# Scheduling of the second mLSTM half, the mixed activation tiles for the gate groups, and the plan of group -6

A Trainium2 kernel in Tile, reviewed for correctness before it was run.

## The reference

~~~python
import math
import jax, jax.numpy as jnp
from jax import lax
import numpy as np
D_MODEL = 4096
BATCH = 1
SEQ = 256
DEPTH = 1
MIX_WIDTH = D_MODEL
ML_HEADS = 8
ML_DV = MIX_WIDTH // 2 // ML_HEADS
ML_DQK = ML_DV // 2
ML_WIDTH = ML_HEADS * ML_DV
ML_QK_WIDTH = ML_HEADS * ML_DQK
ML_CHUNK = 64
ML_CONV = 4
NSA_HEADS = 16
NSA_HD = (MIX_WIDTH - ML_WIDTH) // NSA_HEADS
NSA_GROUPS = 4
NSA_HPG = NSA_HEADS // NSA_GROUPS
NSA_WIDTH = NSA_HEADS * NSA_HD
NSA_KV_WIDTH = NSA_GROUPS * NSA_HD
CMP_STRIDE = 16
CMP_LEN = 2 * CMP_STRIDE
CMP_HIDDEN = 2 * NSA_HD
SEL_LEN = 64
SEL_TOPK = 16
SEL_QBLOCK = 64
WIN = 512
WIN_QBLOCK = 128
N_BRANCH = 3
REL_BUCKETS = 32
REL_MAX_DIST = 128
PLE_DIM = 256
EPS = 1e-6
NEG_INF = -1e30
FORCE_SCORE = 1e4
IN_SPLITS = (ML_QK_WIDTH, ML_QK_WIDTH, ML_WIDTH, ML_WIDTH, ML_WIDTH, ML_HEADS, ML_HEADS,
             NSA_WIDTH, NSA_KV_WIDTH, NSA_KV_WIDTH, NSA_KV_WIDTH, NSA_KV_WIDTH,
             NSA_KV_WIDTH, NSA_KV_WIDTH, NSA_HEADS * N_BRANCH, NSA_WIDTH)
IN_WIDTH = sum(IN_SPLITS)
kernel_name = 'hymba_mlstm_nsa_block'
def _split(u, widths):
    offs = np.cumsum(widths)[:-1].tolist()
    return jnp.split(u, offs, axis=-1)
def _rmsnorm(x, w):
    xf = x.astype(jnp.float32)
    y = xf * lax.rsqrt(jnp.mean(xf * xf, axis=-1, keepdims=True) + EPS)
    return (y * w.astype(jnp.float32)).astype(x.dtype)
def _causal_conv(x, w):
    K, S = w.shape[0], x.shape[1]
    xp = jnp.pad(x, ((0, 0), (K - 1, 0), (0, 0)))
    return sum(xp[:, j:j + S] * w[j] for j in range(K))
def _rel_bucket(dist):
    n = jnp.maximum(dist, 0)
    max_exact = REL_BUCKETS // 2
    nf = jnp.maximum(n, 1).astype(jnp.float32)
    large = max_exact + (jnp.log(nf / max_exact) / math.log(REL_MAX_DIST / max_exact)
                         * (REL_BUCKETS - max_exact)).astype(jnp.int32)
    large = jnp.minimum(large, REL_BUCKETS - 1)
    return jnp.where(n < max_exact, n, large)
def _masked_softmax(scores, mask):
    s = jnp.where(mask, scores, NEG_INF)
    return jnp.where(mask, jax.nn.softmax(s, axis=-1), 0.0)
def _mlstm(q, k, v, log_i, log_f):
    B, S, NH, _ = q.shape
    nc = S // ML_CHUNK
    def to_chunks(a):
        a = a.astype(jnp.float32).reshape((B, nc, ML_CHUNK) + a.shape[2:])
        return jnp.swapaxes(jnp.moveaxis(a, 1, 0), 2, 3)
    tril = jnp.tril(jnp.ones((ML_CHUNK, ML_CHUNK), dtype=bool))
    def step(carry, xs):
        C, n, m = carry
        qc, kc, vc, li, lf = xs
        b = jnp.cumsum(lf, axis=-1)
        D = jnp.where(tril, b[..., :, None] - b[..., None, :] + li[..., None, :], -jnp.inf)
        a = b + m[..., None]
        m_t = jnp.maximum(a, jnp.max(D, axis=-1))
        Dw = jnp.exp(D - m_t[..., None])
        inter = jnp.exp(a - m_t)
        sc = jnp.einsum('bhtd,bhsd->bhts', qc, kc) * Dw
        num = inter[..., None] * jnp.einsum('bhtd,bhdv->bhtv', qc, C) + jnp.einsum('bhts,bhsv->bhtv', sc, vc)
        den = inter * jnp.einsum('bhtd,bhd->bht', qc, n) + jnp.sum(sc, axis=-1)
        h = num / jnp.maximum(jnp.abs(den), jnp.exp(-m_t))[..., None]
        bL = b[..., -1]
        w = bL[..., None] - b + li
        m_new = jnp.maximum(bL + m, jnp.max(w, axis=-1))
        wk = jnp.exp(w - m_new[..., None])
        decay = jnp.exp(bL + m - m_new)
        C_new = decay[..., None, None] * C + jnp.einsum('bhs,bhsd,bhsv->bhdv', wk, kc, vc)
        n_new = decay[..., None] * n + jnp.einsum('bhs,bhsd->bhd', wk, kc)
        return (C_new, n_new, m_new), h
    init = (jnp.zeros((B, NH, ML_DQK, ML_DV), jnp.float32),
            jnp.zeros((B, NH, ML_DQK), jnp.float32),
            jnp.zeros((B, NH), jnp.float32))
    _, h = lax.scan(step, init, (to_chunks(q), to_chunks(k), to_chunks(v),
                                 to_chunks(log_i), to_chunks(log_f)))
    h = jnp.moveaxis(jnp.swapaxes(h, 2, 3), 0, 1)
    return h.reshape(B, S, NH, ML_DV)
def _compress(x, pe, w1, w2):
    B, S, G, hd = x.shape
    seg = x.reshape(B, S // CMP_STRIDE, CMP_STRIDE, G, hd)
    blk = jnp.concatenate([seg[:, :-1], seg[:, 1:]], axis=2) + pe[:, None, :]
    blk = jnp.moveaxis(blk, 2, 3).reshape(B, -1, G, CMP_LEN * hd)
    return jax.nn.silu(blk @ w1) @ w2
def _nsa(q, kc, vc, ks, vs, kwin, vwin, g, q_norm_w, k_norm_w,
         pe_k, pe_v, k_w1, k_w2, v_w1, v_w2, rel_bias):
    B, S = q.shape[:2]
    G, Hg, hd = NSA_GROUPS, NSA_HPG, NSA_HD
    scale = hd ** -0.5
    t = jnp.arange(S)
    qg = _rmsnorm(q.reshape(B, S, G, Hg, hd), q_norm_w)
    kcmp = _rmsnorm(_compress(kc.reshape(B, S, G, hd), pe_k, k_w1, k_w2), k_norm_w[0])
    vcmp = _compress(vc.reshape(B, S, G, hd), pe_v, v_w1, v_w2)
    n_cmp = S // CMP_STRIDE - 1
    cmp_start = jnp.arange(n_cmp) * CMP_STRIDE
    dist_c = t[:, None] - (cmp_start + CMP_LEN - 1)[None, :]
    bias_c = rel_bias[_rel_bucket(dist_c)].reshape(S, n_cmp, G, Hg).transpose(2, 3, 0, 1)
    sc = jnp.einsum('bsghd,bcgd->bghsc', qg, kcmp).astype(jnp.float32) * scale + bias_c.astype(jnp.float32)
    p_c = _masked_softmax(sc, dist_c >= 0)
    o_c = jnp.einsum('bghsc,bcgd->bsghd', p_c.astype(vcmp.dtype), vcmp)
    n_sel = S // SEL_LEN
    sel_start = jnp.arange(n_sel) * SEL_LEN
    overlap = ((cmp_start[:, None] < sel_start[None, :] + SEL_LEN)
               & (cmp_start[:, None] + CMP_LEN > sel_start[None, :])).astype(jnp.float32)
    imp = jnp.einsum('bghsc,cn->bgsn', p_c, overlap)
    cur = (t // SEL_LEN)[:, None]
    blk_i = jnp.arange(n_sel)[None, :]
    forced = (blk_i == 0) | (blk_i == cur) | (blk_i == cur - 1)
    imp = jnp.where(forced, FORCE_SCORE, imp)
    imp = jnp.where(blk_i > cur, NEG_INF, imp)
    k_top = min(SEL_TOPK, n_sel)
    _, idx = lax.top_k(imp, k_top)
    ks_b = _rmsnorm(ks.reshape(B, n_sel, SEL_LEN, G, hd), k_norm_w[1]).transpose(0, 3, 1, 2, 4)
    vs_b = vs.reshape(B, n_sel, SEL_LEN, G, hd).transpose(0, 3, 1, 2, 4)
    nqb = S // SEL_QBLOCK
    q_blocks = jnp.moveaxis(qg.reshape(B, nqb, SEL_QBLOCK, G, Hg, hd), 1, 0)
    idx_blocks = idx.reshape(B, G, nqb, SEL_QBLOCK, k_top).transpose(2, 0, 1, 3, 4)
    t_blocks = t.reshape(nqb, SEL_QBLOCK)
    tbl = rel_bias.reshape(REL_BUCKETS, G, Hg).transpose(1, 0, 2)
    bi = jnp.arange(B)[:, None, None, None]
    gi = jnp.arange(G)[None, :, None, None]
    n_keys = k_top * SEL_LEN
    def sel_block(args):
        qb, ib, tb = args
        kg = ks_b[bi, gi, ib].reshape(B, G, SEL_QBLOCK, n_keys, hd)
        vg = vs_b[bi, gi, ib].reshape(B, G, SEL_QBLOCK, n_keys, hd)
        pos = (ib[..., None] * SEL_LEN + jnp.arange(SEL_LEN)).reshape(B, G, SEL_QBLOCK, n_keys)
        dist = tb[:, None] - pos
        bias = jnp.moveaxis(tbl[gi, _rel_bucket(dist)], -1, 2)
        s = jnp.einsum('bqghd,bgqkd->bghqk', qb, kg).astype(jnp.float32) * scale + bias.astype(jnp.float32)
        pr = _masked_softmax(s, (dist >= 0)[:, :, None])
        return jnp.einsum('bghqk,bgqkd->bqghd', pr.astype(vg.dtype), vg)
    o_s = lax.map(sel_block, (q_blocks, idx_blocks, t_blocks))
    o_s = jnp.moveaxis(o_s, 0, 1).reshape(B, S, G, Hg, hd)
    nwb = S // WIN_QBLOCK
    n_back = WIN // WIN_QBLOCK
    def band(a):
        ap = jnp.pad(a, ((0, 0), (WIN, 0), (0, 0), (0, 0))).reshape(B, nwb + n_back, WIN_QBLOCK, G, hd)
        return jnp.concatenate([ap[:, j:j + nwb] for j in range(n_back + 1)], axis=2)
    kwb = band(_rmsnorm(kwin.reshape(B, S, G, hd), k_norm_w[2]))
    vwb = band(vwin.reshape(B, S, G, hd))
    qw = qg.reshape(B, nwb, WIN_QBLOCK, G, Hg, hd)
    kw_len = (n_back + 1) * WIN_QBLOCK
    qi = jnp.arange(WIN_QBLOCK)
    ki = jnp.arange(kw_len)
    dist_w = qi[:, None] + WIN - ki[None, :]
    k_abs = jnp.arange(nwb)[:, None, None] * WIN_QBLOCK - WIN + ki[None, None, :]
    mask_w = (dist_w >= 0) & (dist_w < WIN) & (k_abs >= 0)
    bias_w = rel_bias[_rel_bucket(dist_w)].reshape(WIN_QBLOCK, kw_len, G, Hg).transpose(2, 3, 0, 1)
    s = jnp.einsum('bnqghd,bnkgd->bnghqk', qw, kwb).astype(jnp.float32) * scale + bias_w.astype(jnp.float32)
    pr = _masked_softmax(s, mask_w[None, :, None, None])
    o_w = jnp.einsum('bnghqk,bnkgd->bnqghd', pr.astype(vwb.dtype), vwb).reshape(B, S, G, Hg, hd)
    gs = jax.nn.sigmoid(g.reshape(B, S, G, Hg, N_BRANCH))
    o = gs[..., 0:1] * o_c + gs[..., 1:2] * o_s + gs[..., 2:3] * o_w
    return o.reshape(B, S, NSA_WIDTH)
def setup_inputs(seed: int = 0) -> dict:
    key = jax.random.key(seed)
    ks = jax.random.split(key, 20)
    L = DEPTH
    def nrm(k, shape, s):
        return s * jax.random.normal(k, shape, jnp.float32)
    return {
        'x': nrm(ks[0], (BATCH, SEQ, D_MODEL), 1.0),
        'p': nrm(ks[1], (DEPTH, BATCH, SEQ, PLE_DIM), 1.0),
        'norm_w': 1.0 + nrm(ks[2], (L, D_MODEL), 0.05),
        'w_in': nrm(ks[3], (L, D_MODEL, IN_WIDTH), D_MODEL ** -0.5),
        'ml_conv_w': nrm(ks[4], (L, ML_CONV, 2 * ML_QK_WIDTH), ML_CONV ** -0.5),
        'ml_i_bias': nrm(ks[5], (L, ML_HEADS), 0.1),
        'ml_f_bias': 3.0 + nrm(ks[6], (L, ML_HEADS), 0.5),
        'ml_head_norm_w': 1.0 + nrm(ks[7], (L, ML_HEADS, ML_DV), 0.05),
        'nsa_q_norm_w': 1.0 + nrm(ks[8], (L, NSA_HD), 0.05),
        'nsa_k_norm_w': 1.0 + nrm(ks[9], (L, N_BRANCH, NSA_HD), 0.05),
        'cmp_pe_k': nrm(ks[10], (L, CMP_LEN, NSA_HD), 0.1),
        'cmp_pe_v': nrm(ks[11], (L, CMP_LEN, NSA_HD), 0.1),
        'cmp_k_w1': nrm(ks[12], (L, CMP_LEN * NSA_HD, CMP_HIDDEN), (CMP_LEN * NSA_HD) ** -0.5),
        'cmp_k_w2': nrm(ks[13], (L, CMP_HIDDEN, NSA_HD), CMP_HIDDEN ** -0.5),
        'cmp_v_w1': nrm(ks[14], (L, CMP_LEN * NSA_HD, CMP_HIDDEN), (CMP_LEN * NSA_HD) ** -0.5),
        'cmp_v_w2': nrm(ks[15], (L, CMP_HIDDEN, NSA_HD), CMP_HIDDEN ** -0.5),
        'rel_bias': nrm(ks[16], (REL_BUCKETS, NSA_HEADS), 0.5),
        'w_out': nrm(ks[17], (L, MIX_WIDTH, D_MODEL), MIX_WIDTH ** -0.5),
        'ple_proj': nrm(ks[18], (L, PLE_DIM, D_MODEL), PLE_DIM ** -0.5),
        'ple_gate': nrm(ks[19], (L, D_MODEL, D_MODEL), D_MODEL ** -0.5),
    }
def reference(x, p, norm_w, w_in, ml_conv_w, ml_i_bias, ml_f_bias, ml_head_norm_w,
              nsa_q_norm_w, nsa_k_norm_w, cmp_pe_k, cmp_pe_v, cmp_k_w1, cmp_k_w2,
              cmp_v_w1, cmp_v_w2, rel_bias, w_out, ple_proj, ple_gate):
    B, S, _ = x.shape
    for layer in range(DEPTH):
        h = _rmsnorm(x, norm_w[layer])
        u = h @ w_in[layer]
        (ml_q, ml_k, ml_v, ml_o, ml_z, ml_i, ml_f,
         ns_q, ns_kc, ns_vc, ns_ks, ns_vs, ns_kw, ns_vw, ns_g, ns_z) = _split(u, IN_SPLITS)
        qk = jax.nn.silu(_causal_conv(jnp.concatenate([ml_q, ml_k], axis=-1), ml_conv_w[layer]))
        mq, mk = jnp.split(qk, 2, axis=-1)
        mq = mq.reshape(B, S, ML_HEADS, ML_DQK)
        mk = mk.reshape(B, S, ML_HEADS, ML_DQK) * (ML_DQK ** -0.5)
        mv = ml_v.reshape(B, S, ML_HEADS, ML_DV)
        log_i = (ml_i + ml_i_bias[layer]).astype(jnp.float32)
        log_f = jax.nn.log_sigmoid((ml_f + ml_f_bias[layer]).astype(jnp.float32))
        hm = _rmsnorm(_mlstm(mq, mk, mv, log_i, log_f).astype(x.dtype), ml_head_norm_w[layer])
        y_ml = hm.reshape(B, S, ML_WIDTH) * jax.nn.sigmoid(ml_o) * jax.nn.silu(ml_z)
        y_ns = _nsa(ns_q, ns_kc, ns_vc, ns_ks, ns_vs, ns_kw, ns_vw, ns_g,
                    nsa_q_norm_w[layer], nsa_k_norm_w[layer], cmp_pe_k[layer], cmp_pe_v[layer],
                    cmp_k_w1[layer], cmp_k_w2[layer], cmp_v_w1[layer], cmp_v_w2[layer],
                    rel_bias) * jax.nn.silu(ns_z)
        x = x + jnp.concatenate([y_ml, y_ns], axis=-1) @ w_out[layer]
        x = x + jax.nn.sigmoid(x @ ple_gate[layer]) * (p[layer] @ ple_proj[layer])
    return x
_drawn_inputs = setup_inputs
def setup_inputs(seed=0):
    import zlib
    import numpy as np
    out = dict(_drawn_inputs(seed))
    spreads = {}
    factors = {'ml_i_bias': 64.0,
     'ml_head_norm_w': 5.669,
     'nsa_q_norm_w': 8.0,
     'nsa_k_norm_w': 8.0,
     'cmp_pe_k': 8.0,
     'cmp_pe_v': 5.381,
     'rel_bias': 6.063}
    for name, (base, spread) in spreads.items():
        noise = np.random.default_rng([zlib.crc32(name.encode()), seed]).standard_normal(out[name].shape)
        drawn = base * np.exp(spread * noise) if base else spread * noise
        out[name] = __import__('jax').numpy.asarray(drawn.astype(out[name].dtype))
    for name, factor in factors.items():
        out[name] = (out[name] * factor).astype(out[name].dtype)
    return out
~~~

## The kernel before

This version passed the check below.

Parts that the change does not touch are left out, as marked.

~~~python
from collections import deque
from contextlib import ExitStack
import numpy as np
import concourse.bass as bass
import concourse.tile as tile
from concourse import mybir
from concourse._compat import with_exitstack
from concourse.masks import make_identity
F32 = mybir.dt.float32
F32R = mybir.dt.float32r
AF = mybir.ActivationFunctionType
OP = mybir.AluOpType
AX = mybir.AxisListType
S = 256
D = 4096
EPS = 1e-6
NEG = -1e30
NCMP = 15
HD = 128
COLS = {"kc": 10256, "vc": 10768, "ks": 11280, "vs": 11792, "kw": 12304, "vw": 12816}
COLS.update({f"nq{i}": 8208 + 512 * i for i in range(4)})
COLS.update({f"mq{i}": 512 * i for i in range(2)})
COLS.update({f"mk{i}": 1024 + 512 * i for i in range(2)})
COLS.update({f"mv{i}": 2048 + 512 * i for i in range(4)})
GATES = [("nz", 0), ("nz", 1), ("mz", 0), ("mo", 0), ("mz", 1), ("mo", 1)]
GATE0 = {"nz": 13376, "mz": 6144, "mo": 4096}
EARLY = {-9: ("vs", "vw"), -8: ("mv0", "mv1"), -7: ("ks", "kw")}
ORDER = ["kc", "vc", "small", -9, -8, -7,
         "nq0", "nq1", "nq2", "nq3", "mq0", "mk0", "mq1", "mk1", "mv2", "mv3"]
WIDE = [n for n in ORDER if n != "small" and n not in EARLY]
LOOK = 3
XN = (16, 19, 22, 25)
RAWB = 6
HALVES = slice(0, 256), slice(256, 512)
def cols(m, j):
    return m[:, :, 256 * j:256 * j + 256]
def stream(m, j, c=slice(0, 512)):
    return m[:, :, 256 * j + c.start // 2:256 * j + c.stop // 2].rearrange("p h b -> p b h")
MIXED = (3, 5, 7, 9, 11, 13)
LATE = (7, 9, 11)
MORE = 1
def _plan(head, mixed, between, tail):
    p = [("C", k) for k in head]
    for m, k in zip(mixed, between):
        ms = m if isinstance(m, tuple) else (m,)
        p += [("a", x) for x in ms] + [("C", k)] + [("c", x) for x in ms]
    return p + [("C", k) for k in tail]
PROJ = [("p", 0), ("p", 1)]
FULL = _plan((0,), (3, 5, 7, (9, 11), 13, 1), (2, 4, 6, 8, 10, 12), (14, 15))
SIX = _plan((0, 1), MIXED, (2, 4, 6, 8, 10, 12), (14, 15))
SHIFT = _plan((0,), MIXED, (1, 2, 4, 6, 8, 10), (12, 14, 15))
PLANS = {g: FULL for g in (-4, -3, -2, 1, 2)}
PLANS[-5] = SIX
PLANS[-9] = PLANS[-7] = SIX
PLANS[-8] = _plan((0, 1, 2, 3, 4, 5), (7, 9, 11, 13), (6, 8, 10, 12), (14, 15))
CMP_AT = range(2, 12, 3)
PLANS[-6] = _plan((0, 1, 2, 3, 4, 5, 6, 8), (7, 9, 11), (10, 12, 13), (14, 15))
PLANS[-1] = PLANS[3] = SHIFT
PLANS[0] = _plan((0, 1, 2, 3, 4, 5, 6, 7), (9, 11, 13), (8, 10, 12), (14, 15))
PLANS[4] = PLANS[0][:8] + PROJ + PLANS[0][8:]
PLANS.update({g: _plan((0,), (), (), ()) + PROJ + _plan((1,), MIXED, (2, 4, 6, 8, 10, 12), (14, 15)) for g in (5, 6, 7)})
class Acc:
    def __init__(self, n):
        self.n, self.i, self.t = n, 0, None
@with_exitstack
def hymba_block(ctx: ExitStack, tc: tile.TileContext, a, out: bass.AP):
    nc = tc.nc
    MM = nc.tensor.matmul
    cp = ctx.enter_context(tc.tile_pool(name="consts", bufs=1))
    sm_ = ctx.enter_context(tc.tile_pool(name="smalls", bufs=1))
    wk = ctx.enter_context(tc.tile_pool(name="work", bufs=1))
    psp = ctx.enter_context(tc.tile_pool(name="psum", bufs=1, space=bass.MemoryType.PSUM))
    drp = ctx.enter_context(tc.tile_pool(name="dram", bufs=1, space=bass.MemoryType.DRAM))
    ctx.enter_context(tc.manual_schedule())
    def bank(bset, i, shape):
        if bset:
            return side(i, shape)
        return psp.tile(shape, F32, tag=f"mm{i // 2}", name=f"mm{i // 2}", bufs=2)
    def side(i, shape):
        return psp.tile(shape, F32, tag=f"sd{i}", name=f"sd{i}")
    def utile(shape):
        return wk.tile(shape, F32, tag="u", name="u", bufs=3)
    def sqtile(shape):
        return wk.tile(shape, F32, tag="sq", name="sq")
    def stile(shape):
        return wk.tile(shape, F32, tag="s", name="s", bufs=3)
    def pttile(shape):
        return wk.tile(shape, F32, tag="pt", name="pt", bufs=2)
    def small(shape, tag, bufs=2):
        return sm_.tile(shape, F32, tag=tag, name=tag, bufs=bufs)
    tables = deque()
    def const(name, shape):
        t = cp.tile(shape, F32, name=name + "_c")
        tables.append(lambda: nc.sync.dma_start(t, a[name]))
        return t
    pad = sm_.tile([128, 16], F32, name="pad")
    nw = cp.tile([128, 32], F32, name="nw")
    nc.scalar.dma_start(nw, a["nw"])
    rel33 = stile([33, 16])
    nc.vector.memset(rel33, NEG)
    nc.scalar.dma_start(rel33[0:32, :], a["rel"])
    oh = wk.tile([33, 912], F32R, tag="sq", name="oh")
    nc.gpsimd.dma_start(oh[:, 0:864], a["onehot"])
    warm = utile([128, 512])
    nc.vector.memset(warm, 0.0)
# ... lines 106 to 109 left out
    idn = cp.tile([128, 128], F32, name="idn")
    make_identity(nc, idn)
    epst = cp.tile([128, 1], F32, name="epst")
    nc.gpsimd.memset(epst, EPS)
    ones = cp.tile([8, 128], F32, name="ones")
# ... lines 115 to 124 left out
    w2 = wk.tile([128, 4, 128], F32, tag="w2", name="w2")
    tables.append(lambda: nc.sync.dma_start(w2, a["w2"]))
    rt = cp.tile([128, 2], F32, name="rt")
    cw = cp.tile([128, 3], F32, name="cw")
    biasc = cp.tile([128, 23, 16], F32, name="biasc")
    nc.gpsimd.memset(biasc[:, 15:23], NEG)
    gi = cp.tile([128, 2, 64], F32, name="gi")
    sg = cp.tile([128, 2, 48], F32, name="sg")
    kct = cp.tile([128, 4, NCMP], F32, name="kct")
    vcmp = wk.tile([128, 4, 128], F32, tag="vcmp", name="vcmp")
    mrow = cp.tile([8, 256], F32, name="mrow")
    gt = cp.tile([128, 3, 8], F32, name="gt")
    em = cp.tile([128, 2, 8], F32, name="em")
    hss = cp.tile([128, 2, 8], F32, name="hss")
    rr = cp.tile([128, 2, 8], F32, name="rr")
    mrow_d = drp.tile([8, 256], F32, name="mrow_d")
    rext_d = drp.tile([16, 384], F32, name="rext_d")
    fifo, urgent, third = deque(), deque(), deque()
    behind = deque()
    done = set()
    def step(queues=None):
        for queue in queues or (urgent, fifo, third):
            if queues is None and queue is fifo and fifo:
                step([third])
            while queue:
                try:
                    next(queue[0])
# ... lines 152 to 155 left out
    def require(flag):
        n = 0
        while flag not in done:
            n += 1
            assert step() and n < 10000, flag
    def rsqrt(dst, src, n):
        nc.scalar.activation(dst, src, AF.Sqrt, scale=1.0 / n, bias=epst[0:dst.shape[0]])
# ... lines 163 to 169 left out
    def t_rms():
        ssq = small([128, 2, 4], "ssq")
        for j in range(4):
            while f"xn{j}" not in done:
                yield
            for t in range(2):
                nc.scalar.activation(nat[j][:, t], nat[j][:, t], AF.Square, accum_out=ssq[:, t, j:j + 1])
                if (j, t) == (3, 1):
                    urgent.append(t_mix((7, 9, 11, 13), "e", "e"))
                yield
        ss = small([128, 2], "ss")
# ... lines 181 to 216 left out
    def t_c(ps, flag, kv):
# ... lines 218 to 220 left out
        ct = wk.tile([128, 4, 256], F32, tag="qt", name="ct", bufs=2)
# ... lines 222 to 229 left out
    def t_xp():
        for q in range(4):
            if q % 2 == 0:
                held["xq"] = wk.tile([128, 2, 8, 120], F32, tag=f"nat{q // 2}", name="xq")
# ... lines 234 to 249 left out
            cb[kp] = new
        done.add("moved")
    def t_small_evac(ps, flag, st):
        nc.vector.tensor_copy(st, ps[0][:, 0:256])
        done.add(flag)
        yield
    def t_small(st):
        while "own-9" not in done:
            yield
        p = side(0, [128, 2, 64])
        for t in range(2):
            MM(p[:, t, :], st[:, t * 128:(t + 1) * 128], fold, start=True, stop=True)
        yield
        for t in range(2):
            scaled(gi[:, t], p[:, t], t, t == 0)
        yield
        nc.scalar.activation(sg, gi[:, :, 16:64], AF.Sigmoid)
        yield
        p = side(0, [8, 2, 256])
        for t in range(2):
            for k in range(2):
                nc.tensor.transpose(p[:, k, t * 128:(t + 1) * 128], gi[:, t, 8 * k:8 * k + 8], idn)
        yield
        rows = sqtile([8, 4, 256])
        li, xf, na, ft = (rows[:, k] for k in range(4))
        nc.scalar.activation(li, p[:, 0], AF.Identity, bias=gb[:, 0:1])
        nc.scalar.activation(xf, p[:, 1], AF.Identity, bias=gb[:, 1:2])
        nc.vector.scalar_tensor_tensor(na, xf, -1.0, xf, op0=OP.mult, op1=OP.min)
        nc.vector.tensor_scalar_min(xf, xf, 0.0)
        yield
        nc.scalar.activation(na, na, AF.Exp)
        nc.scalar.activation(na, na, AF.Ln, bias=1.0)
        yield
        nc.vector.tensor_sub(xf, xf, na)
        for t in range(2):
            c = slice(t * 128, (t + 1) * 128)
            nc.vector.tensor_tensor_scan(ft[:, c], ones, xf[:, c], 0.0, OP.mult, OP.add)
        yield
        nc.vector.tensor_sub(li, li, ft)
        nc.vector.tensor_tensor_scan(mrow[:, 0:128], li[:, 0:128], li[:, 0:128], 0.0, OP.max, OP.max)
        c0 = small([8, 1], "c0", 1)
        nc.vector.tensor_add(c0, ft[:, 127:128], mrow[:, 127:128])
        nc.vector.tensor_tensor_scan(mrow[:, 128:256], li[:, 128:256], li[:, 128:256], c0, OP.max, OP.max)
        yield
        gx = na[:, 0:128]
        nc.vector.tensor_scalar(gx, li[:, 0:128], ft[:, 127:128], None, op0=OP.add)
        nc.vector.tensor_add(ft, ft, mrow)
        nc.gpsimd.dma_start(mrow_d, mrow)
        yield
        p = side(1, [128, 5, 8])
        for i, src in enumerate((li[:, 0:128], gx, li[:, 128:256], ft[:, 0:128], ft[:, 128:256])):
            nc.tensor.transpose(p[:, i, :], src, idn[0:8, 0:8])
        yield
        nc.vector.tensor_copy(gt, p[:, 0:3, :])
        nc.scalar.activation(em, p[:, 3:5, :], AF.Exp, scale=-1.0)
        done.add("small")
        yield
    def normed(u):
        sq = sqtile([128, 8, 128])
        v = u.rearrange("p t (h d) -> p (t h) d", d=128)
        nc.scalar.activation(sq, v, AF.Square)
        yield
        ss = small([128, 8], "ss8")
        nc.vector.tensor_reduce(ss, sq, axis=AX.X, op=OP.add)
        yield
        nc.scalar.activation(ss, ss, AF.Sqrt, scale=1.0 / HD, bias=epst)
        yield
        nc.vector.reciprocal(ss, ss)
        nc.vector.tensor_tensor(v, v, ss[:, :, None].to_broadcast([128, 8, 128]), op=OP.mult)
        yield
    def t_k(u, br):
        if br == 0:
            for i, n in enumerate(("kh", "kl")):
                held[n] = wk.tile([128, 4, 2, 256], F32R, tag=f"nat{i}", name=n)
        kh, kl = held["kh"], held["kl"]
        yield from normed(u)
        pp = [transposed(u, 0), transposed(u, 1)]
        yield
        c = cw[:, br + 1:br + 2]
        for t in range(2):
            r = slice(t * 128, (t + 1) * 128)
            nc.scalar.activation(kh[:, :, br, r], pp[t], AF.Copy, scale=c)
            nc.vector.scalar_tensor_tensor(kl[:, :, br, r], pp[t], c, kh[:, :, br, r], op0=OP.mult, op1=OP.subtract)
        yield
    def t_cmp1(ps):
        hs = held["hs"] = pttile([128, 256])
        for kv in range(2):
            r = slice(64 * kv, 64 * kv + 60)
            nc.scalar.activation(hs[r], ps[r], AF.Silu)
        done.add("cmp1")
        yield
    def t_cmp2():
        hs = held["hs"]
        hp = wk.tile([128, 2, 4, 128], F32, tag="qt", name="hp", bufs=2)
        nc.gpsimd.memset(hp, 0.0)
        yield
        pp = [side(2, [128, 2, 60]), side(3, [128, 2, 60])]
# ... lines 347 to 383 left out
    def t_evac(ps, flag):
        held[flag] = evac_u(ps, flag)
        unread.append(flag)
        yield
    def t_nq(flag, g):
# ... lines 389 to 393 left out
        qh, ql = (wk.tile([128, 4, 256], F32R, tag="qt", name=n, bufs=2) for n in ("qh", "ql"))
# ... lines 395 to 403 left out
        def load_tb(h):
            tb[h] = wk.tile([128, 256], F32, tag="tb", name="tb", bufs=3)
# ... lines 406 to 410 left out
        yield
        while "cmp" not in done:
            yield
        pc = side(0, [128, 8, NCMP])
# ... lines 415 to 456 left out
        def scores(i):
# ... lines 458 to 464 left out
            MM(psd[i], qh[:, h, r], kl2, start=False, stop=True)
            if t == 0 and h + 2 < 4:
                load_tb(h + 2)
        def bias_max(i):
# ... lines 469 to 497 left out
        def pv(i):
            h, t = units[i]
            for b in range(2):
                for s in range(t + 1):
                    MM(o[t][:, h, :], ptb[i][:, b, s, :], v[:, s, b, g * 128:(g + 1) * 128],
                       start=False, stop=(i == 6 + t and b == 1 and s == t))
        def at(f, i):
            if 0 <= i < 8:
                f(i)
        for i in range(11):
# ... lines 508 to 517 left out
            if i < 8:
                behind.append(lambda i=i: (coef(i), scale(i)))
            yield
        if g % 2 == 0:
            nat[2 + g // 2] = wk.tile([128, 2, 1024], F32, tag=f"nat{2 + g // 2}", name=f"y{2 + g // 2}")
# ... lines 523 to 527 left out
    def t_mqk(flag, k, j):
# ... lines 529 to 545 left out
        r = wk.tile([128, 4, 256], F32, tag="qt", name="mqk", bufs=2)
# ... lines 547 to 549 left out
    def new_mv(i):
        mv = wk.tile([128, 2176], F32, tag="ab"[i], name="mv")
# ... lines 552 to 561 left out
    def t_mlstm(j):
        q, k, v = held["m0"], held["m1"], held[f"mv{j}"]
        mbs = {}
        def load_m(hl):
            mbs[hl] = wk.tile([128, 2, 128], F32, tag="tb", name="mb", bufs=3)
            nc.gpsimd.dma_start(mbs[hl], bass.AP(tensor=mrow_d.tensor, offset=mrow_d.offset + (4 * j + hl) * 256,
                                                 ap=[[0, 128], [1, 256]]))
        for hl in range(2):
            load_m(hl)
        y = nat[j] = wk.tile([128, 2, 1024], F32, tag=f"nat{j}", name=f"y{j}")
        yield
        st = [{} for _ in range(4)]
        def scores(hl):
            ps = st[hl]["ps"] = side(hl % 2, [128, 3, 128])
            MM(ps[:, 0:2, :].rearrange("p a b -> p (a b)"), k[:, hl, 0:128], q[:, hl, :], start=True, stop=True)
            MM(ps[:, 2, :], k[:, hl, 128:256], q[:, hl, 128:256], start=True, stop=True)
        def decay(hl):
            h, mb = 4 * j + hl, mbs.pop(hl)
            if hl + 2 < 4:
                load_m(hl + 2)
            w = st[hl]["w"] = stile([128, 3, 128])
            tm = st[hl]["tm"] = stile([128, 2, 128])
            nc.vector.tensor_tensor(tm, mb, future[:, None, :].to_broadcast([128, 2, 128]), op=OP.add)
            nc.scalar.activation(w[:, 1], mb[:, 1], AF.Exp, bias=gt[:, 1, h:h + 1], scale=-1.0)
        def decay2(hl):
            h, w, tm = 4 * j + hl, st[hl]["w"], st[hl]["tm"]
            nc.scalar.activation(w[:, 0], tm[:, 0], AF.Exp, bias=gt[:, 0, h:h + 1], scale=-1.0)
            nc.scalar.activation(w[:, 2], tm[:, 1], AF.Exp, bias=gt[:, 2, h:h + 1], scale=-1.0)
        def weigh(hl):
            sc = st[hl]["sc"] = pttile([128, 3, 128])
            nc.vector.scalar_tensor_tensor(sc, st[hl]["ps"], 128 ** -0.5, st[hl]["w"], op0=OP.mult, op1=OP.mult)
        def values(hl):
            sc = st[hl]["sc"]
            n = st[hl]["n"] = [side(2, [128, 257]), side(3, [128, 257])]
            MM(n[0], sc[:, 0], v[:, 0, hl, :], start=True, stop=True)
            MM(n[1], sc[:, 1], v[:, 0, hl, :], start=True, stop=False)
            MM(n[1], sc[:, 2], v[:, 1, hl, :], start=False, stop=True)
        def normal(hl):
            h, n = 4 * j + hl, st[hl]["n"]
            dn = small([128, 2], "dn")
            for t in range(2):
                den = n[t][:, 256:257]
                d = dn[:, t:t + 1]
                nc.vector.tensor_tensor(d, den, em[:, t, h:h + 1], op=OP.max)
                nc.vector.scalar_tensor_tensor(d, den, -1.0, d, op0=OP.mult, op1=OP.max)
            nc.vector.reciprocal(dn, dn)
            jk = stile([128, 2, 256])
            for t in range(2):
                nc.scalar.activation(jk[:, t], n[t][:, 0:256], AF.Square, scale=dn[:, t:t + 1],
                                     accum_out=hss[:, t, h:h + 1])
                nc.scalar.activation(y[:, t, hl * 256:hl * 256 + 256], n[t][:, 0:256], AF.Copy, scale=dn[:, t:t + 1])
        stages = (scores, decay, decay2, weigh, values, normal)
        for i in range(12):
            for hl in range(4):
                if 0 <= i - 2 * hl < 6:
                    stages[i - 2 * hl](hl)
            yield
        hs = slice(4 * j, 4 * j + 4)
        rsqrt(rr[:, :, hs], hss[:, :, hs], 256)
        done.add(f"ml{j}")
        yield
    sh, sl = [None] * 8, [None] * 8
    def new_stat(c):
        sh[c] = wk.tile([128, 4, 256], F32R, tag=f"sh{c}", name=f"sh{c}")
        sl[c] = wk.tile([128, 4, 256], F32R, tag=f"sl{c}", name=f"sl{c}")
    cb = {}
    def mixed_tiles(kp, tag="b"):
        if tag == "e":
            if kp in (3, 7, 11):
                held["cb"] = wk.tile([128, 2, 2, 4, 128], F32R, tag={3: "a", 7: "nat2", 11: "nat3"}[kp], name="cb")
            t = held["cb"][:, int(kp in (5, 9, 13))]
            return t[:, 0], t[:, 1]
        if kp == MORE:
            t = wk.tile([128, 2, 4, 128], F32R, tag="a" if tag == "b" else "b", name="cb")
        elif kp in (3, 5):
            t = wk.tile([128, 2, 4, 128], F32R, tag="qt", name="cb", bufs=2)
        elif kp == 7:
            t = wk.tile([128, 2, 4, 128], F32R, tag="sq", name="cb")
        elif kp == 13:
            return [wk.tile([128, 4, 128], F32R, tag="pt", name="cb", bufs=2) for _ in range(2)]
        else:
            if kp == 9:
                held["cb"] = wk.tile([128, 2, 2, 4, 128], F32R, tag=tag, name="cb")
            t = held["cb"][:, int(kp == 11)]
        return t[:, 0], t[:, 1]
    def t_mix(kps, flag, tag="b", gap=0):
        f = {}
        for i in range(len(kps) + 1):
            if i:
                nc.vector.tensor_sub(cb[kps[i - 1]][1], f[i - 1], cb[kps[i - 1]][0])
                done.add(f"{flag}{kps[i - 1] // 2}m")
            if i == len(kps):
                return
            c, b = kps[i] // 2, 2 * (kps[i] % 2)
            v = f[i] = stile([128, 4, 128])
            nc.vector.tensor_add(v.rearrange("p a t -> p (a t)"), sh[c][:, b:b + 2].rearrange("p k t -> p (k t)"),
                                 sl[c][:, b:b + 2].rearrange("p k t -> p (k t)"))
            nc.vector.tensor_sub(v[:, 3:0:-2], v[:, 1::-1], v[:, 3:0:-2])
            nc.vector.tensor_sub(v[:, 0], v[:, 0], v[:, 3])
            nc.vector.tensor_sub(v[:, 2], v[:, 2], v[:, 0])
            for _ in range(1 + gap):
                yield
# ... lines 664 to 667 left out
    def t_stat(chunks, weighted, bset=1, pace=2, pause=0):
        def chunk(c, col0, gate, flag):
# ... lines 670 to 679 left out
            for half in range(2):
                p, hs = pp[half], slice(2 * half, 2 * half + 2)
                w = [hnw[:, col0 // 128 + 2 * half + i:col0 // 128 + 2 * half + i + 1] for i in range(2)] if scales else None
                if 2 * c + half in MIXED or flag == f"y{MORE // 2}" and half == MORE % 2:
                    f[half] = stile([128, 4, 128])
                    if scales:
# ... lines 686 to 698 left out
            for half in range(2):
                p, hs = pp[half], slice(2 * half, 2 * half + 2)
                if scales and half in f:
                    nc.vector.tensor_sub(sl[c][:, hs].rearrange("p k t -> p (k t)"),
                                         f[half].rearrange("p a t -> p (a t)"),
# ... lines 704 to 712 left out
            for v in f.values():
                nc.vector.tensor_sub(v[:, 3:0:-2], v[:, 1::-1], v[:, 3:0:-2])
                nc.vector.tensor_sub(v[:, 0], v[:, 0], v[:, 3])
                nc.vector.tensor_sub(v[:, 2], v[:, 2], v[:, 0])
            if not f:
                return
            yield
# ... lines 720 to 727 left out
        under_way, waiting = deque(), deque(chunks)
        while under_way or waiting:
            for _ in range(len(under_way)):
                g = under_way.popleft()
                if next(g, g) is not g:
                    under_way.append(g)
            if waiting and pause <= 0 and waiting[0][2] in done:
                g = chunk(*waiting.popleft())
                next(g)
                under_way.append(g)
                pause = pace
            pause -= 1
            yield
    units = []
    def gemm_unit(src, mm, pre=None, post=None, kind="wide"):
        units.append(dict(src=src, mm=mm, pre=pre, post=post, kind=kind))
    ngroup = [0]
    evq = []
    def wide_group(name, w, stat_flag, post, marks=None):
        flag = f"ev_{name}"
        box = {}
        prev = evq[-2] if len(evq) >= 2 else None
        evq.append(flag)
        def start():
            if prev:
                require(prev)
            box["ps"] = [psp.tile([128, 512], F32, tag=f"mm{t}", name=f"mm{t}", bufs=2) for t in range(2)]
        for u in range(16):
            def mm(hi, lo, u=u):
                for j in range(2):
                    c, k = divmod(2 * u + j, 4)
                    first, last = (u == 0 and j == 0), (u == 15 and j == 1)
                    for s, m, st in ((sh, hi, first), (sl, hi, False)):
                        for t in range(2):
                            MM(box["ps"][t], s[c][:, k, t * 128:(t + 1) * 128], stream(m, j), start=st, stop=False)
                    for t in range(2):
                        MM(box["ps"][t], sh[c][:, k, t * 128:(t + 1) * 128], stream(lo, j), start=False, stop=last)
            def pre(u=u):
                if u == 0:
                    start()
                if stat_flag and u % 2 == 0:
                    require(f"{stat_flag}{u // 2}")
            def fin(u=u):
                if marks and u % 2:
                    done.add(f"{marks}{u // 2}")
                if u == 15:
                    post(box["ps"], flag)
            gemm_unit(w[u], mm, pre, fin)
    def add(*gens):
        fifo.extend(gens)
    xraw = {}
    def split_x(k):
        c, kk = divmod(k, 4)
        if kk == 0:
            new_stat(c)
        x = xraw[c][:, kk]
        nc.scalar.activation(sh[c][:, kk], x, AF.Copy, scale=nw[:, k:k + 1])
        nc.vector.scalar_tensor_tensor(sl[c][:, kk], x, nw[:, k:k + 1], sh[c][:, kk],
                                       op0=OP.mult, op1=OP.subtract)
    def evac(ps, flag):
        while len(unread) > 1:
            assert step()
        urgent.append(t_evac(ps, flag))
    def p1_post(name):
        kind, i = name[:2], name[2:]
        i = int(i) if i.isdigit() else 0
        def post(ps, flag):
            if name == "kc":
                add(t_c(ps, flag, 0))
                urgent.append(t_mix((3, 5), "e", "e"))
            elif name == "vc":
                add(t_c(ps, flag, 1), t_xp())
            elif kind == "nq":
                evac(ps, flag)
                add(t_nq(flag, i))
            elif kind in ("mq", "mk"):
                evac(ps, flag)
                add(t_mqk(flag, int(kind == "mk"), i))
                if name == "mk0":
                    add(t_mlstm(0))
                if name == "mk1":
                    add(t_mix(LATE, "x", "a"))
            elif kind == "mv":
                if i == 2:
                    require("nq3")
                urgent.append(t_mv(ps, flag, i))
                if i == 3:
                    add(t_mlstm(1), t_mix((13, 3, 5), "x", "a", 1))
        return post
    def small_group():
        flag = "ev_small"
        box = {}
        def post():
            st = pttile([128, 256])
            urgent.append(t_small_evac(box["ps"], flag, st))
            add(t_small(st), t_move())
        prev = evq[-2]
        evq.append(flag)
        def pre():
            require(prev)
            box["ps"] = [psp.tile([128, 512], F32, tag=f"mm{t}", name=f"mm{t}", bufs=2) for t in range(2)]
        for u in range(4):
            def mm(hi, lo, u=u):
                for j in range(8):
                    c, k = divmod(8 * u + j, 4)
                    MM(box["ps"][0][:, 0:256], hi[:, j], sh[c][:, k], start=(u == 0 and j == 0), stop=False)
                    MM(box["ps"][0][:, 0:256], hi[:, j], sl[c][:, k], start=False, stop=(u == 3 and j == 7))
            gemm_unit(a["w_small"][u], mm, pre if u == 0 else None,
                      post if u == 3 else None, kind="narrow")
    cbox = {}
    def cmp_unit(u):
        def pre():
            if u == 0:
                require("own-9")
                cbox["ps"] = side(3, [128, 256])
            if u % 4 == 0:
                require(f"xq{u // 4}")
        def mm(raw, _):
            o = cbox["ps"]
            for j in range(2):
                l = 2 * u + j
                for kv in range(2):
                    MM(o[64 * kv:64 * kv + 60], xq[l // 8][:, l % 8, 60 * kv:60 * kv + 60],
                       raw[:, j, 256 * kv:256 * kv + 256], start=(l == 0), stop=(l == 31))
        gemm_unit(a["w1"][u], mm, pre, (lambda: urgent.append(t_cmp1(cbox["ps"]))) if u == 15 else None, kind="raw")
    def t_p():
        pr = utile([128, 2, 256])
        nc.sync.dma_start(pr, a["p"])
        yield
        ph, pl = (wk.tile([128, 2, 256], F32R, tag=tag, name=n) for n, tag in (("ph", "w2"), ("pl", "vcmp")))
        nc.scalar.activation(ph, pr, AF.Copy)
        nc.vector.tensor_sub(pl, pr, ph)
        held["ph"], held["pl"] = ph, pl
        done.add("p")
        yield
    def load_x(g, t):
        if t == 0:
            nat[g] = wk.tile([128, 2, 1024], F32, tag=f"nat{g}", name=f"x1_{g}")
# ... lines 866 to 884 left out
    def t_x1_own(g, own):
        while f"mix{g}" not in done:
            yield
        for j in range(2):
# ... lines 889 to 909 left out
    def t_out_own(g, own, us, pj):
        while f"mix{g}" not in done:
            yield
        x1 = nat[g - 4]
        if g == 7:
            parts = [(j, t, c) for j in range(2) for t in range(2) for c in (HALVES if t and j else (slice(0, 512),))]
            for i, second in ((0, 0), (1, 0), (0, 1), (1, 1), (2, 0), (3, 0), (2, 1), (4, 0), (3, 1), (4, 1)):
                j, t, c = parts[i]
                if not second:
                    nc.vector.tensor_add(us[j][:, t, c], own[t][j].t[:, c], us[j][:, t, c])
                    nc.scalar.activation(us[j][:, t, c], us[j][:, t, c], AF.Sigmoid)
# ... lines 921 to 942 left out
    def t_gate_own(g, own, us):
        while f"mix{g}" not in done:
            yield
        for j in range(2):
# ... lines 947 to 966 left out
    def t_early_own(g, own, us):
        while f"mix{g}" not in done:
            yield
        for j in range(2):
# ... lines 971 to 974 left out
        if g == -9:
            held["v"] = wk.tile([128, 2, 2, 512], F32, tag="b", name="vsw")
# ... lines 977 to 988 left out
        if g == -7:
            add(t_k(us[1], 0), t_k(us[0], 1))
            third.append(t_cmp2())
    def emit(seq):
        for acc, s, m in seq:
            MM(acc.t, s, m, start=acc.i == 0, stop=acc.i == acc.n - 1)
            acc.i += 1
    def pair_group(g, w, stat):
        plan = PLANS[g]
        bset = g % 2
        nC, nM = (sum(1 for kind, _ in plan if kind == x) for x in "Ca")
# ... lines 1000 to 1037 left out
        def finish(kp):
            if g in (-1, 3):
                left[kp // 2] -= 1
                if not left[kp // 2]:
                    done.add(f"p{1 + (g == 3)}_{kp // 2}")
        first, first_a = [True], [True]
        def unit(src, split, mm, kp=None, opens=False, post=None):
            def pre():
                if first[0]:
                    start()
                    first[0] = False
                if kp is not None:
                    require(f"{stat}{kp // 2}" + ("m" if opens else ""))
                if opens and first_a[0]:
                    start_oth()
                    first_a[0] = False
            units.append(dict(src=src, mm=mm, pre=pre, post=post, kind="pair", split=split))
        def sums(kp, k):
            r0, r = raw[kp]
# ... lines 1057 to 1064 left out
        def split_and_sum(r, kp=None):
            low = split_all(r)
            def rest():
                hl = low()
                if opened and opened[0][0] != kp:
                    sums(*opened.popleft())
                return hl
            return rest
        def c_unit(kp, k, last):
            split = split_and_sum
            def mm(hi, lo):
                bl = blocks(kp)
                if last:
                    tail.append((bl, k, hi, lo))
                    if len(tail) < 4:
                        return
# ... lines 1081 to 1086 left out
                    for c in HALVES:
                        for i in range(4):
                            bl, k_, hi, lo = tail[i]
                            for s, m in ((0, hi), (1, hi), (0, lo)):
                                MM(own[t][j].t[:, c], bl(k_, t)[s], stream(m, j, c), start=False, stop=i == 3 and m is lo and c is HALVES[1])
                    return
                for j in range(2):
# ... lines 1094 to 1098 left out
        def a_units(kp):
# ... lines 1100 to 1102 left out
            def split2(r):
                raw[kp].append(r)
                low = split_all(r, keep=True)
                def rest():
# ... lines 1107 to 1118 left out
        def c_units(kp, last):
# ... lines 1120 to 1125 left out
            def post():
                finish(kp)
                if last:
                    urgent.append(t_x1_oth(g, oth) if 0 <= g < 4 else t_out_oth(g, oth, us))
                    if g in (-1, 3):
                        new_activations(g, range(2), 0)
            unit(None, lambda _: split_and_sum(raw[kp][0], kp), mm1)
            unit(None, lambda _: split_and_sum(raw[kp][1], kp), mm2, post=post)
        def p_unit(j):
# ... lines 1135 to 1149 left out
            def t_pj():
                if j == 0:
                    pj[0] = wk.tile([128, 2, 2, 512], F32, tag="a", name="pj")
# ... lines 1153 to 1156 left out
                yield
            units.append(dict(src=a["ple_proj"][2 * (g - 4) + 1 - j], mm=mm, pre=pre, post=lambda: urgent.append(t_pj()),
                              kind="pair", split=lambda r: split_all(r)))
        marks = max(i for i, (kind, _) in enumerate(plan) if kind == "c")
        for i, (kind, kp) in enumerate(plan):
            if kind == "C":
                for k in range(2):
                    c_unit(kp, k, g == 7 and i >= len(plan) - 2)
                    if g == -8 and 2 * i + k in CMP_AT:
                        for u in range(4):
                            cmp_unit(4 * CMP_AT.index(2 * i + k) + u)
# ... lines 1168 to 1173 left out
            t = i - (7 if g == 0 else 2)
            if 0 <= t < 2 and 0 <= g < 4:
                after = units[-1]["post"]
                def late(t=t, after=after):
# ... lines 1178 to 1183 left out
        def end():
            if fin:
                fin()
            if g < -6:
                urgent.append(t_early_own(g, own, us))
            elif g < 0:
                urgent.append(t_gate_own(g, own, us))
            elif g < 4:
                urgent.append(t_x1_own(g, own))
            else:
                urgent.append(t_out_own(g, own, us, pj[0]))
            if g in (-1, 3):
                new_activations(g, range(2, 8), 1)
            if g == 1:
                add(t_p())
            if g == -6:
                add(t_mix((MORE,), "x", "a", 3))
        units[-1]["post"] = end
    done.update(f"{n}{c}" for n in "ex" for c in range(8))
# ... lines 1203 to 1218 left out
    def load(n):
# ... lines 1220 to 1224 left out
        raws[n] = wk.tile([128, 8, 64] if units[n]["kind"] == "narrow" else [128, 2, 512], F32, tag="raw", name="raw", bufs=RAWB)
# ... lines 1226 to 1230 left out
        if n in XN:
            j = XN.index(n)
            nat[j] = wk.tile([128, 2, 1024], F32, tag=f"nat{j}", name=f"xn{j}")
            nc.sync.dma_start(nat[j], a["x"][:, j * 1024:(j + 1) * 1024].rearrange("(t p) c -> p t c", p=128))
        elif n >= 16 and tables:
            tables.popleft()()
    held_raw = [0]
    def split_tiles():
        return (wk.tile([128, 2, 512], F32R, tag="whi", name="whi", bufs=LOOK + 1),
                wk.tile([128, 2, 512], F32R, tag="wlo", name="wlo", bufs=LOOK + 1))
    def split_all(r, keep=False):
        hi, lo = split_tiles()
        nc.scalar.activation(hi, r, AF.Copy)
        def low():
            nc.vector.tensor_sub(lo, r, hi)
            held_raw[0] -= not keep
            return hi, lo
        return low
# ... lines 1249 to 1256 left out
    def split_high(n):
# ... lines 1258 to 1263 left out
        elif kind == "narrow":
            hl = wk.tile([128, 8, 128], F32R, tag="whi", name="whl", bufs=LOOK + 1)
# ... lines 1266 to 1294 left out
    N = len(units)
    loads = deque(n for n in range(N) if units[n]["src"] is not None)
    def load_some():
        while loads and held_raw[0] < RAWB:
            held_raw[0] += 1
            load(loads.popleft())
# ... lines 1301 to 1307 left out
    for n in range(N):
        if n + LOOK < N:
            split_low(n + LOOK)
        while behind:
            behind.popleft()()
        load_some()
# ... lines 1314 to 1327 left out
        if n >= 3:
            step([fifo])
            step([third])
    while step():
        pass
def _bucket(dist):
# ... lines 1334 to 1390 left out
def kernel(**inputs):
# ... lines 1392 to 1395 left out
    args = {n: nc.dram_tensor(f"in_{n}", v.shape, mybir.dt.from_np(v.dtype), kind="ExternalInput").ap()
            for n, v in arrays.items()}
    out = nc.dram_tensor("out_x", (S, D), F32, kind="ExternalOutput").ap()
# ... lines 1399 to 1403 left out
~~~

## The change

The change starts the second mLSTM half while the last value projections are still streaming, so its first scores and decays run early and the value matmuls wait for `ev_mv3`. The mixes of blocks 9 and 11 move to the `third` queue, and block 7 stays ahead of the mLSTM in `fifo`. Group -6 can then open its mixed products two blocks earlier and also mix block 13, sharing the plan of group -8. One more `yield` in `t_small` gives the gate rows time before their transposes.

~~~diff
--- before.py
+++ after.py
@@ -53,9 +53,9 @@
 PLANS[-5] = SIX
 PLANS[-9] = PLANS[-7] = SIX
 PLANS[-8] = _plan((0, 1, 2, 3, 4, 5), (7, 9, 11, 13), (6, 8, 10, 12), (14, 15))
 CMP_AT = range(2, 12, 3)
-PLANS[-6] = _plan((0, 1, 2, 3, 4, 5, 6, 8), (7, 9, 11), (10, 12, 13), (14, 15))
+PLANS[-6] = PLANS[-8]
 PLANS[-1] = PLANS[3] = SHIFT
 PLANS[0] = _plan((0, 1, 2, 3, 4, 5, 6, 7), (9, 11, 13), (8, 10, 12), (14, 15))
 PLANS[4] = PLANS[0][:8] + PROJ + PLANS[0][8:]
 PLANS.update({g: _plan((0,), (), (), ()) + PROJ + _plan((1,), MIXED, (2, 4, 6, 8, 10, 12), (14, 15)) for g in (5, 6, 7)})
@@ -295,8 +295,9 @@
         nc.vector.tensor_scalar(gx, li[:, 0:128], ft[:, 127:128], None, op0=OP.add)
         nc.vector.tensor_add(ft, ft, mrow)
         nc.gpsimd.dma_start(mrow_d, mrow)
         yield
+        yield
         p = side(1, [128, 5, 8])
         for i, src in enumerate((li[:, 0:128], gx, li[:, 128:256], ft[:, 0:128], ft[:, 128:256])):
             nc.tensor.transpose(p[:, i, :], src, idn[0:8, 0:8])
         yield
@@ -611,8 +612,10 @@
                                      accum_out=hss[:, t, h:h + 1])
                 nc.scalar.activation(y[:, t, hl * 256:hl * 256 + 256], n[t][:, 0:256], AF.Copy, scale=dn[:, t:t + 1])
         stages = (scores, decay, decay2, weigh, values, normal)
         for i in range(12):
+            while i == 4 and j and "ev_mv3" not in done:
+                yield
             for hl in range(4):
                 if 0 <= i - 2 * hl < 6:
                     stages[i - 2 * hl](hl)
             yield
@@ -805,15 +808,16 @@
                 add(t_mqk(flag, int(kind == "mk"), i))
                 if name == "mk0":
                     add(t_mlstm(0))
                 if name == "mk1":
-                    add(t_mix(LATE, "x", "a"))
+                    third.append(t_mix(LATE[1:], "x", "a"))
+                    add(t_mix(LATE[:1], "x"), t_mlstm(1))
             elif kind == "mv":
                 if i == 2:
                     require("nq3")
                 urgent.append(t_mv(ps, flag, i))
                 if i == 3:
-                    add(t_mlstm(1), t_mix((13, 3, 5), "x", "a", 1))
+                    add(t_mix((13,), "x", "a", 1), t_mix((3, 5), "x", "a", 2))
         return post
     def small_group():
         flag = "ev_small"
         box = {}
~~~

## The check

The check is the build for the chip, then a run in the instruction-level simulator with its race detector on. The run must end, and the outputs must be finite and agree with the reference within bounds. The ways it can end:

A. it passes
B. a data race: two accesses to the same memory (SBUF, PSUM or DRAM) that nothing orders, a PSUM bank conflict among them
C. a semaphore race: a wait that different increments can meet, or an increment or clear that is not ordered with a wait and can change what the wait sees
D. deadlock or hang: instructions wait on each other for ever, whether the build finds the cycle, the simulator stops, or the run times out
E. NaN or inf turns up in an output or on the way
F. wrong values: finite, but they differ from the reference by more than the check allows
G. a read of memory that was never written or still holds another tile's data, or an access out of bounds
H. the build refuses the kernel: no space, an operand or instruction that the hardware rules do not allow, or a check of the builder such as low-precision accumulation
I. the chip stops the program with an error

## The review, before the run

Tile makes the semaphores here, so the risk lies in emission order: a generator may use a tile before it exists, or reopen a single-slot tag whose old tile still has later readers.

**`held["mv1"]` (least trusted).** `t_mlstm(1)` binds `held[f"mv{j}"]` on its first step. It now enters `fifo` at the post of `mk1`, one group before `mv2` is evacuated. The new gate, `while i == 4 and j and "ev_mv3" not in done`, protects the contents, not the binding. Tag "b" still holds `vsw` until `nq3`, so `new_mv(1)` can run no earlier than that. If it runs inside `t_mv`, the mLSTM must not start before the post of `mv2`. `t_mqk` and the mix of 7 stand ahead of it, perhaps 8 to 12 steps plus backlog, against 16 units. The creating line and the full step rate are not shown. A miss is a lookup failure at build on every run.

**Tag "a".** Blocks 9 and 11 take tag "a", one slot, last held by `mv0`. Before, `fifo` order put that after `t_mlstm(0)`. Now `third.append(t_mix(LATE[1:], "x", "a"))` can run beside it. At the post of `mk1`, `while len(unread) > 1` guarantees only that `mk0` was consumed. `t_mlstm(0)` needs about 14 steps, and the groups `mq1` and `mk1` give 32 units, which should suffice unless the attention backlog is long. If `values(3)` of half 0 came later in the code than the new tile's first write, the build would find a slot deadlock.

**Values and the gate.** `values(0)` first runs at i = 4, so no read of v is emitted before the gate. `ev_mv3` also frees the PSUM pair, so it should follow the evacuation that writes v. That evacuation is in `urgent`, which `step()` serves first, so `fifo` parked at the gate cannot block it. Nothing required before `ev_mv3` is queued behind the mLSTM: `x3m` comes from the mix of 7 ahead of it, and `x4m` and `x5m` come from `third`.

**Slots held at the gate.** In tag "s", `w` and `tm` of head 1 are live (2 of 3). A mix holds one at a time, since `f[i-1]` gets its last read before the next `stile`. The peak is 3. At i = 5, `jk`, `w` and one mix tile also make 3. One "pt" slot holds `sc`; "tb" holds heads 2 and 3. Bank sd1 holds the scores of head 1; in the shown code, `mv2` and `mv3` accumulate in the mm tags.

**Shared `held["cb"]`.** With flag "x", only 9 sets it and 11 reads it, in one generator. Block 7 uses "sq", 3 and 5 use "qt", and 13 uses "pt". Interleaving is safe. Blocks 3, 5 and 13 remain behind `t_mlstm(1)` in `fifo`, so q, k and `sc` have their last reads first.

**Group -6.** Block 13 now opens with `require("x6m")`, which `t_mix((13,), "x", "a", 1)` sets. `nC` and `nM` are counted from the plan, so start/stop flags follow. The same plan already runs for -8, also an even group. The `cmp_unit` insertion tests `g == -8`. Opening after 12 units instead of 16 matters if the other accumulators use the side banks. From the gate the mLSTM has about 9 steps left, which fits 12 units.

**`t_small`.** The extra `yield` precedes `side(1)`. Its result is announced by `done.add("small")`, and the plain head of -8 has 12 units plus 16 compression units.

**Numerics.** One more block uses the hi/lo mixed form, as -8 and the later groups already do. No new precision loss is expected.

The two open points depend on emission order, which is fixed when the kernel is built. Small adjustments such as the separate gaps of 1 and 2 suggest a schedule tuned against working builds.

A 0.70, B 0.02, C 0.01, D 0.10, E 0.01, F 0.03, G 0.04, H 0.08, I 0.01
Forecast: A

## The result

The version deadlocked.

~~~text
DeadlockException: Deadlock detected!
Tile u_7240 (needed by I-7241, InstMemset from kernel.py::534) is waiting for a slot of tag 'u' (without tag= or offset=, a tile's tag is its name) of pool 'work' (bufs=3); all of that tag's slots are held by u_6378, u_6739, u_7075.
Tile cb_6783 (needed by I-6784, InstActivation from kernel.py::668) is waiting for a slot of tag 'a' of pool 'work' (bufs=1); all of that tag's slots are held by mv_2524.
Tile raw_6820 (needed by I-6821, InstDMACopy from kernel.py::1234) is waiting for a slot of tag 'raw' (without tag= or offset=, a tile's tag is its name) of pool 'work' (bufs=6); all of that tag's slots are held by raw_6657, raw_6680, raw_6701, raw_6725, raw_6756, raw_6786.
If the tiles on a line above must be live at the same time, raise bufs= for their tag or give some of them another tag.
  line 1403, in kernel: with tile.TileContext(nc) as tc:
~~~

## The repair

A later version passed the same check. Against the failing version:

~~~diff
--- before.py
+++ after.py
@@ -662,18 +662,22 @@
             nc.vector.tensor_sub(v[:, 3:0:-2], v[:, 1::-1], v[:, 3:0:-2])
             nc.vector.tensor_sub(v[:, 0], v[:, 0], v[:, 3])
             nc.vector.tensor_sub(v[:, 2], v[:, 2], v[:, 0])
             for _ in range(1 + gap):
                 yield
             cb[kps[i]] = mixed_tiles(kps[i], tag)
             nc.scalar.activation(cb[kps[i]][0], v, AF.Copy)
             for _ in range(1 + gap):
                 yield
+    def t_late():
+        while "ml0" not in done:
+            yield
+        yield from t_mix(LATE[1:], "x", "a")
     def t_stat(chunks, weighted, bset=1, pace=2, pause=0):
         def chunk(c, col0, gate, flag):
             src, o = nat[col0 // 1024], col0 % 1024
             scales = col0 // 128 in weighted
             pp = [bank(bset, 2 * (c % 2) + half, [128, 2, 256]) for half in range(2)]
             for i in range(4):
                 for t in range(2):
                     k = o + i * 128
                     nc.tensor.transpose(pp[i // 2][:, i % 2, t * 128:(t + 1) * 128], src[:, t, k:k + 128], idn)
@@ -803,19 +807,19 @@
             elif kind == "nq":
                 evac(ps, flag)
                 add(t_nq(flag, i))
             elif kind in ("mq", "mk"):
                 evac(ps, flag)
                 add(t_mqk(flag, int(kind == "mk"), i))
                 if name == "mk0":
                     add(t_mlstm(0))
                 if name == "mk1":
-                    third.append(t_mix(LATE[1:], "x", "a"))
+                    third.append(t_late())
                     add(t_mix(LATE[:1], "x"), t_mlstm(1))
             elif kind == "mv":
                 if i == 2:
                     require("nq3")
                 urgent.append(t_mv(ps, flag, i))
                 if i == 3:
                     add(t_mix((13,), "x", "a", 1), t_mix((3, 5), "x", "a", 2))
         return post
     def small_group():
~~~

## Which parts matter

Each of these was run through the same check:

- only the part of the repair at lines 671 to 671 (from `def t_stat(chunks, weighted, bset=1, pace=2, pause=0):`) of the failing version: deadlocked, as before

## Why

**The tile and its holder.** The line that waits is `nc.scalar.activation(cb[kps[i]][0], v, AF.Copy)`, line 668, in `t_mix`. A `cb` tile that `t_mix` takes under tag "a" after `mv0` can only be block 9. Block 7 takes "sq", 13 takes "pt", and 3 and 5 take "qt". The early "e" mix of block 3 was queued back at the post of `kc`. The holder `mv_2524` comes from `new_mv(0)`, which uses `"ab"[i]`. It is `held["mv0"]`, and `t_mlstm(0)` reads it in `values`.

**Order before the change.** `add(t_mix(LATE, "x", "a"))` put the mix into `fifo` behind `t_mlstm(0)`. `fifo` runs its head generator to the end before the next. Every read of `mv0` therefore stood earlier in the code than the first write of `cb`.

**Order after it.** `third.append(t_mix(LATE[1:], "x", "a"))` takes the mix out of that line. With `gap=0` it reaches `mixed_tiles(9, "a")` and the write on its second step. `t_mlstm(0)` emits its last read of `mv0` at `values(3)`, trip i = 10, its twelfth step. It also stands behind the attention generators and two `t_mqk` in `fifo`. In the code shown, `third` gets a step about as often as `fifo` does. No line shown finishes `t_mlstm(0)` before the post of `mk1`.

**The cycle.** In code order `mv_2524` is first, then I-6784, then at least one remaining access of `mv_2524`. I-6784 waits for the slot, and the slot is freed only after that last access. The access must in turn need work from ScalarE that stands after I-6784, such as an `Exp` for the weights `w`, or an `AF.Copy` split of a weight tile for the matmuls in between. By its name `tc.manual_schedule()` keeps each engine to the order of the code, and ScalarE is in order, as the Trainium skill's "PSUM — Partial Sum Buffer" states for its queue, so nothing behind I-6784 moves.

The other two lines fit as consequences. `raw_6820` waits for raw tiles whose splits, as in `split_all`, start on ScalarE. `u_7240` is a memset at line 534, in `t_mqk`, and is numbered later than `cb_6783`. So some `t_mqk` had still to reach that line. This fits a `fifo` that was behind but does not prove it, since the `t_mqk` of `mk1` is queued at the same post as the mix.

**The repair.** `t_late` yields until "ml0" is in `done`, then runs the same mix. `done.add(f"ml{j}")` comes after the twelve trips of `t_mlstm`, so the first write of `cb` again follows every read of `mv0` in the code. This cures the order; it does not merely quiet the check. Both of its edits are needed. The run with only the definition of `t_late` deadlocked as before, since nothing called it. The call alone would name a function that does not exist (not run).

The rest of the change stays in the passing version and is not a fault there: `PLANS[-6] = PLANS[-8]`, the gate at `i == 4`, the extra `yield`, the earlier `t_mlstm(1)` and the split of the mixes of 13, 3 and 5.

**Not settled.** The message does not say which read of `mv0` came last, nor how far `t_mlstm(0)` had got at I-6784. Which `t_mqk` owns I-7241 is also open, and parts of the driver loop are left out.

## On a chip

The build stops, so no program reaches the chip. The objection is to a real circular wait: with the same order and slots, ScalarE would stand at the block 9 copy for ever, because its queue is strict FIFO (the Trainium skill, "PSUM — Partial Sum Buffer"). That is an inference from the page and the code; no run on hardware is shown.

## The review in hindsight

The review found the place and the consequence: "If `values(3)` of half 0 came later in the code than the new tile's first write, the build would find a slot deadlock." It left the point open, with "`t_mlstm(0)` needs about 14 steps, and the groups `mq1` and `mk1` give 32 units, which should suffice unless the attention backlog is long."

That count needs a short `fifo` at the post of `mk0`, which was not checked. The shown code does not assure it. At the post of `mk0` the loop `while len(unread) > 1` lets `mq0` stand unread, so the last attention generator may still be running there. At the post of `mk1` the same loop, as the review itself says, "guarantees only that `mk0` was consumed". `t_mlstm(0)` stands directly behind the `t_mqk` of `mk0` in `fifo`, so all of its steps may still be to come when the mix is appended. The lines that empty `unread` are not shown.

It also did not count the other side: the mix takes the slot on its second step. The place it trusted least, the binding of `held["mv1"]`, remains in the passing version. Its closing argument, that small gaps suggest a schedule "tuned against working builds", says nothing about the order of these reads and writes.

## What to carry to other kernels

When a generator moves from a serial queue to one that runs beside it, list every tag with a single slot that it writes. For each, find the line that now places the last read of the old tile earlier in the code. Ample spare steps are not such a line; a wait on a flag set after the last read is, as `"ml0"` was here. A loop that drains the queue until an input is taken, such as `while len(unread) > 1`, says nothing about the generators queued behind the one that took it.
